# A change to a kernel

A Trainium2 kernel in raw Bass. Each change is traced through the code before it is run; then its result is given, and at the end why.

## The inputs

From the reference program:

~~~python
D_MODEL = 1024
BATCH = 1
SEQ = 256
DEPTH = 2
GRID_W = 64
CTX_LEN = 256
N_MIXERS = 3
EXPAND = 2
E_WIDTH = EXPAND * D_MODEL
HEAD_DIM = 128
N_Q_HEADS = E_WIDTH // HEAD_DIM
N_KV_HEADS = max(1, N_Q_HEADS // 4)
Q_PER_KV = N_Q_HEADS // N_KV_HEADS
KV_WIDTH = N_KV_HEADS * HEAD_DIM
WINDOW = 128
ATTN_BLOCK = 128
ROPE_THETA = 10000.0
S5_GROUP = 16
S5_GROUPS = E_WIDTH // S5_GROUP
S5_STATE = 64
S5_CHUNK = 128
HG_HEAD_DIM = 128
HG_HEADS = E_WIDTH // HG_HEAD_DIM
HG_CHUNK = 64
ATTN_IN = 2 * E_WIDTH + 2 * KV_WIDTH
S5_IN = 2 * E_WIDTH
HG_IN = 5 * E_WIDTH
NORM_EPS = 1e-5
NEG_INF = -1e30
A_GROUPS = 8
A_GROUP_DIM = 64
A_WIDTH = A_GROUPS * A_GROUP_DIM
A_CHUNK = 128
B_HEADS = 8
B_HEAD_DIM = 64
B_WIDTH = B_HEADS * B_HEAD_DIM
B_BRANCHES = ((128, 1), (512, 4), (2048, 16))
B_BLOCK = 128
C_HEADS = 4
C_DK = 128
C_DV = 256
C_GATE_RANK = 16
C_TAU = 16.0
C_CHUNK = 64
D_FF = 2816
CONV_W = 3
EPS = 1e-6
NEG = -1e30
N_EVEN = (DEPTH + 1) // 2
N_ODD = DEPTH // 2
def setup_inputs(seed=0):
    out = dict(first_inputs(seed))
    for name, value in second_inputs(seed + 1).items():
        if name != "x":
            out[name + "_2"] = value
    return out
def setup_inputs(seed=0):
    import zlib
    import numpy as np
    out = dict(_drawn_inputs(seed))
    spreads = {}
    factors = {'ctx': 8.0,
     'c_ctx': 4.273,
     'ada_b': 8.0,
     'attn_sink': 8.0,
     's5_w_in': 3.814,
     's5_lam_re': 64.0,
     's5_lam_im': 64.0,
     's5_log_step': 64.0,
     's5_b_re': 64.0,
     's5_b_im': 64.0,
     's5_c_re': 64.0,
     's5_c_im': 64.0,
     's5_d': 4.176,
     's5_glu_w': 8.0,
     's5_glu_b': 8.0,
     'ev_a_ln_g_2': 3.061,
     'ev_a_ln_b_2': 8.0,
     'ev_q_g_2': 7.619,
     'ev_k_g_2': 7.746,
     'ffn_conv_b_2': 6.837}
    for name, (base, spread) in spreads.items():
        noise = np.random.default_rng([zlib.crc32(name.encode()), seed]).standard_normal(out[name].shape)
        drawn = base * np.exp(spread * noise) if base else spread * noise
        out[name] = jnp.asarray(drawn.astype(out[name].dtype))
    for name, factor in factors.items():
        out[name] = (out[name] * factor).astype(out[name].dtype)
    return out
~~~

## The kernel

This version passes the check below. Parts that the changes do not touch are left out, as marked.

~~~python
from contextlib import ExitStack, contextmanager
import numpy as np
import concourse.bass as bass
from concourse import mybir
F32 = mybir.dt.float32
F32R = mybir.dt.float32r
I32 = mybir.dt.int32
ALU = mybir.AluOpType
ACT = mybir.ActivationFunctionType
AX = mybir.AxisListType.X
P = 128
DM = 1024
KT = DM // P
NL = 256
NC = 256
LT = NL // P
TT = (NL + NC) // P
NTOK = NL + NC
E = 2048
ET = E // P
HD = 128
# ... lines 22 to 24 left out
NW = 512
# ... lines 26 to 30 left out
    def __init__(self, eng, sem, passed=None):
        self.eng, self.sem, self.base, self.k, self.passed = eng, sem, 0, 0, passed
    def run(self, ins):
        ins.then_inc(self.sem, 1)
        self.k += 1
        self.eng.wait_ge(self.sem, self.base + self.k)
        if self.passed is not None:
            self.eng.sem_inc(self.passed, 1)
# ... lines 39 to 47 left out
    def __init__(self, nc, ctx, d):
        self.nc, self.d = nc, d
        sb = lambda name, shape: ctx.enter_context(nc.sbuf_tensor(f"resident_{name}", shape, F32))
        self.ring = sb("ring", [P, 2, KT * NW])
        self.x = sb("x", [P, LT, DM])
        self.ident = sb("ident", [P, P])
        self.modT = sb("modT", [P, 2, 16, 2])
        self.eps = sb("eps", [P, 2])
        self.landed = [ctx.enter_context(nc.semaphore(f"weights_landed{s}")) for s in range(2)]
        many = lambda n, c: [ctx.enter_context(nc.semaphore(f"{n}{s}")) for s in range(c)]
        self.s5_unit_landed, self.s5_w_landed, self.gate_landed = many("s5_unit_landed", 4), many("s5_w_landed", 2), many("gate_landed", 4)
        self.spent = []
        self.used = [0, 0]
    def load(self, eng, slot, src):
        eng.dma_start(self.ring[:, slot, :], src).then_inc(self.landed[slot], 16)
    def tile(self, slot):
        return self.ring[:, slot, :].rearrange("p (k n) -> p k n", k=KT)
def phase(core, name):
    nc = core.nc
    class Ph:
# ... lines 68 to 77 left out
        def sb(s, n, shape, dt=F32):
            return s.ctx.enter_context(nc.sbuf_tensor(f"{name}_{n}", shape, dt))
        def ps(s, n, shape):
            return s.ctx.enter_context(nc.psum_tensor(f"{name}_{n}", shape, F32))
        def sem(s, n):
            s.sems.append(nc.alloc_semaphore(name=f"{name}_{n}"))
            return s.sems[-1]
# ... lines 85 to 87 left out
def prefetch(core, eng, units):
    for s in range(2):
        core.load(eng, s, units[s])
# ... lines 91 to 106 left out
def stream_products(core, pe, groups, halves, ntt, lhs, bank, mm_done, half_used, free, rows=P, after=None):
    def group(g, parity):
        for sem, n in free:
# ... lines 110 to 139 left out
def stream_turns(eng, groups):
    def run(body):
        if groups > 3:
            with eng.Fori(0, groups // 2) as i:
                for parity in range(2):
                    body(i * 2 + parity, parity)
            for g in range(groups // 2 * 2, groups):
                body(g, g % 2)
        else:
            for g in range(groups):
                body(g, g % 2)
# ... lines 151 to 160 stand in the diff
        self.lead_made, self.rest_made, self.x_lead_made, self.x_rest_made = [ph.sem(n) for n in ("lead_made", "rest_made", "x_lead_made", "x_rest_made")]
        self.used = [ph.sem(f"used{j}") for j in range(2)]
        self.landed_before = list(core.used)
        for s in range(2):
            core.used[s] += (groups * halves + 1 - s) // 2
    def loads(self, sp, tiles):
        n = self.groups * self.halves
        if n > 4:
            with sp.Fori(0, (n - 2) // 2) as i:
                for s in range(2):
                    sp.wait_ge(self.rest_made, i * 4 + 2 * (s + 1))
                    self.core.load(sp, s, tiles[i * 2 + 2 + s])
        for u in range(2 + (n - 2) // 2 * 2 if n > 4 else 2, n):
            sp.wait_ge(self.rest_made, 2 * (u - 1))
            self.core.load(sp, u % 2, tiles[u])
    def following(self, sp, tiles):
        sp.wait_ge(self.rest_made, 2 * self.groups * self.halves)
# ... lines 178 to 180 left out
    def lead(self, act, g, parity, h, j, first=False):
        r = self._slot(g, parity, h)
        per = 16 if self.halves == 2 else 8
        act.wait_ge(self.core.landed[r], g * per + (0 if self.halves == 2 else -8 * r) + 16 * (self.landed_before[r] + 1))
        if not first:
            if j == 0:
                act.wait_ge(self.used[0], g * self.halves + h)
            elif h > 0:
# ... lines 189 to 212 stand in the diff
                dve.wait_ge(self.x_lead_made, piece + 1)
                self.core.nc.vector.tensor_tensor(self.lhs[1][:, ks], self.src[:, ks], self.lhs[0][:, ks].bitcast(F32), ALU.subtract).then_inc(self.x_rest_made, 1)
    def _ahead(self, g, parity, final):
        for h in range(1, self.halves):
# ... lines 217 to 221 left out
    def ahead_scalar(self, act, g, parity, final=False):
        for at in self._ahead(g, parity, final):
            self.lead(act, *at)
    def ahead_vector(self, dve, g, parity, final=False):
# ... lines 226 to 237 left out
    def products(self, pe, bank, free, part_wait=None, between=None, unrolled=False):
        nc, last_half = self.core.nc, 2 * self.halves - 1
        def group(g, parity):
            for sem, n in free:
                pe.wait_ge(sem, g * n + 1)
            for half in range(2 * self.halves):
                j = half % 2
                pe.wait_ge(self.rest_made, g * (2 * self.halves) + half + 1)
                if self.src is not None:
                    pe.wait_ge(self.x_rest_made, half + 1)
                for t in range(self.ntt):
                    for k in range(HK):
# ... lines 250 to 256 stand in the diff
                        last.then_inc(self.mm_done, 1)
                if half < last_half:
                    last.then_inc(self.used[j], 1)
                if between is not None and (g, half) == (0, 0):
# ... lines 261 to 272 left out
def modulation(core, xc):
    nc, d = core.nc, core.d
    with phase(core, "ada") as ph:
# ... lines 276 to 279 left out
        ps = [ph.ps(f"ps{s}", [P, 512]) for s in range(2)]
        psT = ph.ps("psT", [P, 64])
        s_in, s_silu, s_const = ph.sem("in"), ph.sem("silu"), ph.sem("const")
        mm_done, mod_done, turned = ph.sem("mm_done"), ph.sem("mod_done"), ph.sem("turned")
# ... lines 284 to 360 left out
    def __init__(self, core, ph, layer, xc, parts, banks, temps):
        self.core, self.layer, self.xc, self.parts, self.banks, self.temps = core, layer, xc, parts, banks, temps
        self.turned, self.lead_made, self.value_made, self.rest_made = [ph.sem("h_" + n) for n in ("turned", "lead_made", "value_made", "rest_made")]
# ... lines 364 to 366 left out
        core = self.core
# ... lines 368 to 401 left out
        ps = [[ph.ps(f"ps{s}{t}", [P, NW]) for t in range(TT)] for s in range(2)]
        mm_done, act_free, dve_free, tables = ph.sem("mm_done"), ph.sem("act_free"), ph.sem("dve_free"), ph.sem("tables")
        steps, silu_done = ph.sem("steps"), ph.sem("silu_done")
        NT = (2 * E + 2 * KVW) // NW
        split = Split(core, ph, NT, 1, TT, mm_done, lhs=hparts)
        spare = ph.sb("spare", [P, DM])
        mod = ModulatedParts(core, ph, 0, xc, hparts, [ps[1][t] for t in range(TT)], [m[:, t, :] for m in (straight, crossed) for t in range(LT)])
        weights = InputWeights(core, ph, 0, W_QKVZ, [core.x[:, s // 2, s % 2 * NW:(s % 2 + 1) * NW] for s in range(4)], [xc[:, s // 2, s % 2 * NW:(s % 2 + 1) * NW] for s in range(4)], [spare[:, s * NW:(s + 1) * NW] for s in range(2)])
# ... lines 410 to 498 left out
        yz = ph.sb("yz", [P, TT, HD])
# ... lines 500 to 517 left out
        weights = InputWeights(core, ph, W_QKVZ, NWB - W_QKVZ, [core.x[:, s // 2, s % 2 * NW:(s % 2 + 1) * NW] for s in range(4)], [xc[:, s // 2, s % 2 * NW:(s % 2 + 1) * NW] for s in range(4)], [spare[:, s * NW:(s + 1) * NW] for s in range(2)])
# ... lines 519 to 683 left out
    for dst, src in more:
        sp.dma_start(dst, src).then_inc(sem, 16)
    return 16 * (len(rows) + len(more))
def residual_normalized(core, name, weights, xs, yzT, following, again):
    nc, d = core.nc, core.d
    n = len(xs)
    with phase(core, name) as ph:
        gate = ph.sb("gate", [P, 2, DM])
        ln_g, ln_b = ph.sb("ln_g", [P, KT]), ph.sb("ln_b", [P, KT])
# ... lines 693 to 696 left out
        ps = [[ph.ps(f"ps{s}{t}", [P, NW]) for t in range(n)] for s in range(2)]
        names = ["mm_done", "rows_ready", "steps", "var_ready", "std_ready", "off_ready", "normed"]
        mm_done, rows_ready, steps, var_ready, std_ready, off_ready, normed = [ph.sem(x) for x in names]
        split = Split(core, ph, 2, 2, n, mm_done, src=yzT)
        quads = EarlyQuads(core, ph)
        more = [(ln_g[:], d["ln_gT"]), (ln_b[:], d["ln_bT"]), *again]
        with ph.block() as block:
# ... lines 704 to 734 left out
            def _(dve):
# ... lines 736 to 744 left out
                def offset(t):
# ... lines 746 to 748 left out
                for s in range(2):
                    split.ahead_vector(dve, s, s, s == 1)
                    for t in range(n):
                        x, r = xs[t]
                        cols = slice(s * NW, (s + 1) * NW)
                        dve.wait_ge(mm_done, s * n + t + 1)
# ... lines 755 to 757 left out
                        if s == 1:
                            v.bn_aggr(mv[:, t, :], stats[:, t]).then_inc(var_ready, 1)
# ... lines 760 to 766 stand in the diff
        gate = ph.sb("gate", [P, 1, DM])
        g_row = ph.sb("g_row", [P, DM])
        b_row = ph.sb("b_row", [P, DM])
        stats = ph.sb("stats", [P, n, 2, 6])
        mv = ph.sb("mv", [P, n, 2])
        rstd = ph.sb("rstd", [P, n])
# ... lines 773 to 779 stand in the diff
            def _(sp):
                residual_rows(core, ph, sp, rows_ready, layer, (0,), gate, more)
                split.loads(sp, d[weights])
                sp.wait_ge(split.rest_made, 2 * split.groups * split.halves)
                following(sp)
# ... lines 785 to 818 left out
SN = E // SG
SS = 64
CH = 8
LC, CC = NL // CH, NC // CH
NCH = LC + CC
CT = E // P
# ... lines 825 to 827 left out
NQ = 4
# ... lines 829 to 851 left out
    loads, b_loaded, steps, to_act, from_act, powers, staged, turned, emptied, stored, bb_made = [ph.sem("tab_" + n) for n in names]
    halves = (slice(0, SS), slice(SS, P))
# ... lines 854 to 875 left out
        bank = banks[n % 2][:].rearrange("p (k c) g -> p k c g", k=2)
# ... lines 877 to 883 left out
        part = lambda c: src[:, c, :].rearrange("p (q g) -> p q g", q=NQ)
# ... lines 885 to 914 left out
        chain = Chain(dve, steps)
# ... lines 916 to 936 left out
        chain.run(v.scalar_tensor_tensor(out=V("r"), in0=V("k"), scalar=-TP1, in1=V("ei"), op0=ALU.mult, op1=ALU.add))
        for part in (TP2, TP3):
# ... lines 939 to 970 left out
        chain, v, half = Chain(dve, bb_made), nc.vector, SN // 2
# ... lines 972 to 986 left out
NWB = SN // WB
W_QKVZ = 36
class InputWeights:
    RING = 4
    def __init__(self, core, ph, first, blocks, b, q, t2):
        self.core, self.first, self.blocks, self.b, self.q, self.t2 = core, first, blocks, b, q, t2
        self.b_in, self.q_in, self.out = [[ph.sem(f"wp_{n}{s}") for s in range(self.RING)] for n in ("b_in", "q_in", "out")]
        self.t2_made, self.scaled, self.made = [ph.sem("wp_" + n) for n in ("t2_made", "scaled", "made")]
    def load(self, sp, n):
        d, s = self.core.d, n % self.RING
        if n >= self.RING:
            sp.wait_ge(self.made, 2 * (n - self.RING + 1))
            sp.wait_ge(self.out[s], 16 * (n // self.RING))
        at = (self.first + n) * WB
        q, b = d["s5_q"], d["s5_bT"]
        for c in range(2):
            sp.dma_start(self.q[s][:, c * WB * P:(c + 1) * WB * P],
                         bass.AP(tensor=q.tensor, offset=q.offset + (c * SN + at) * P, ap=[[2 * SN * P, CH], [0, SG], [1, WB * P]])).then_inc(self.q_in[s], 16)
        sp.dma_start(self.b[s], bass.AP(tensor=b.tensor, offset=b.offset + at * 2 * P,
                                        ap=[[0, CH], [SN * 2 * P, SG], [1, WB * 2 * P]])).then_inc(self.b_in[s], 16)
# ... lines 1007 to 1037 left out
    def __init__(self, core, ph):
        self.core = core
        self.ptab = ph.sb("vp_ptab", [P, CH, 2, QG])
        self.cc = ph.sb("vp_cc", [P, 2, 2, P])
        self.v = [ph.sb(f"vp_v{c}", [P, 4 * P]) for c in range(2)]
        self.tmp = ph.sb("vp_tmp", [P, 4 * P])
        self.tab_in, self.steps, self.made = [ph.sem("vp_" + n) for n in ("tab_in", "steps", "made")]
        self.c_in, self.out = [[ph.sem(f"vp_{n}{s}") for s in range(2)] for n in ("c_in", "out")]
        self.count = SN // 4 - self.FIRST
# ... lines 1047 to 1064 left out
        chain = Chain(pool, self.steps)
# ... lines 1066 to 1099 left out
    for k in range(2):
        s5_weights_load(core, sp, k)
def gate_region(core, u):
# ... lines 1103 to 1109 stand in the diff
    STEPS = CT + OUT + 1
# ... lines 1111 to 1117 stand in the diff
        S = nc.alloc_sbuf_tensor_at("ssm_S", [P, 2, 2, NCH, QG], F32, offset=low)
        t1, t2 = ph.sb("t1", [P, 2, LC // 2, QG]), ph.sb("t2", [P, 2, LC // 2, QG])
        apow = ph.sb("apow", [P, 2, LEVELS, 3, QG])
# ... lines 1121 to 1129 left out
        gb = ph.sb("gb", [P, 4, NL])
# ... lines 1131 to 1138 left out
        sem = ph.sem
        lead_made, rest_made, u_done, u_kept, z_done, z_made = [sem(n) for n in "lead_made rest_made u_done u_kept z_done z_made".split()]
        s_done, s_kept, ul_made, scanned, hs_made, steps = [sem(n) for n in "s_done s_kept ul_made scanned hs_made steps".split()]
        l_done, l_kept, lag0_made, cn_made, v_steps, v_made = [sem(n) for n in "l_done l_kept lag0_made cn_made v_steps v_made".split()]
        y_done, y_kept, turned, g_made, cleared, feed_made = [sem(n) for n in "y_done y_kept turned g_made cleared feed_made".split()]
        u_stored, lag_stored, T_landed, g_stored, z_stored, feed_in = [sem(n) for n in "u_stored lag_stored T_landed g_stored z_stored feed_in".split()]
# ... lines 1145 to 1151 stand in the diff
        units = SsmUnits.at
        is_ct = lambda k: 0 <= k < CT
        lagged = d["lags"]
        def windows(k):
            return bass.AP(tensor=lagged.tensor, offset=lagged.offset + k * SG * CG * LAGW, ap=[[SG, CH], [LAGW, SG * CG], [1, P]])
        with ph.block() as block:
            @block.sync
            def _(sp):
# ... lines 1160 to 1188 left out
                for n in range(STEPS + 1):
# ... lines 1190 to 1197 left out
                    if n == CT + BACK + 1:
                        sp.wait_ge(s_done, 2 * CT)
                        for u in range(2):
                            gate_load(core, sp, u)
                    if is_ct(n - 1):
                        sp.wait_ge(u_kept, n)
                        to = d["u"][n - 1]
                        sp.dma_start(bass.AP(tensor=to.tensor, offset=to.offset, ap=[[CH * NCH, CG], [CG * CH * NCH, SG], [1, CH * NCH]]), us[:]).then_inc(u_stored, 16)
                    done = units(n - 1)
# ... lines 1207 to 1213 stand in the diff
                    if is_ct(kl):
                        sp.wait_ge(lag0_made, 2 * kl + 2)
                        for j in range(4):
                            sp.dma_start(lagged[kl].rearrange("m (q j) w -> j m q w", j=4)[j], lags[32 * j:32 * j + SG]).then_inc(lag_stored, 16)
                        if kl + 2 < CT:
# ... lines 1219 to 1234 left out
                    if kl == 0:
                        sp.wait_ge(spilled, 16)
# ... lines 1237 to 1246 left out
                        sp.wait_ge(v_made, 4 * (k + 1))
                        table_load(k // 4 + 2)
# ... lines 1249 to 1255 stand in the diff
                g = nc.gpsimd
                mod.rests(pool)
# ... lines 1258 to 1262 left out
                for r in range(MADE):
                    k, h, q = r // 2, r % 2, r // 8
                    if r == 2:
                        pool.wait_ge(feed_in, 80)
                        g.tensor_tensor(feed[:], feed[:], mask[:].unsqueeze(1).to_broadcast([P, SN // 4, SG]), ALU.mult).then_inc(feed_made, 1)
# ... lines 1268 to 1380 left out
            def _(act):
                sc = nc.scalar
                def lead(u):
                    act.wait_ge(core.s5_unit_landed[u % 4], 16 * (u // 4 + 1))
                    if u >= 2:
                        act.wait_ge(u_done, min(u - 1, CT))
                        if u - 1 > CT:
                            act.wait_ge(z_done, u - 1 - CT)
                    sc.activation(w_lead[:, u % 2], s5_unit(core, u).rearrange("p (k c) -> p k c", k=KT), ACT.Copy).then_inc(lead_made, 1)
                def negate(k):
# ... lines 1391 to 1393 left out
                    sc.activation(cn[:, k % 2], cc[:, k % 2, 1, :], ACT.Copy, scale=-1.0).then_inc(cn_made, 1)
                lead(0)
                mod.leads(act)
                for n in range(STEPS):
                    k, kl = n - OUT, n - LAG
                    if is_ct(kl):
                        if kl:
                            act.wait_ge(lag_stored, 64 * kl)
                        for q in range(2):
# ... lines 1403 to 1414 stand in the diff
                        if q:
                            act.wait_ge(y_done, k)
                        fw = S[lo, q % 2, :, CC - 1:CC - 1 + LC, :].rearrange("p c s g -> p c g s")
                        bw = S[hi, q % 2, :, CC - 1:CC - 1 + LC, :].rearrange("p c s g -> p c g s")
                        sc.activation(hs[lo], fw, ACT.Copy)
                        sc.activation(hs[hi], bw[:, :, :, ::-1], ACT.Copy).then_inc(hs_made, 1)
# ... lines 1421 to 1433 left out
                    if is_ct(n - BACK):
# ... lines 1435 to 1442 left out
                        for h in range(2):
                            act.wait_ge(s_done, 2 * m + h + 1)
                            gs = slice(at + 4 * h, at + 4 * h + 4)
                            to = lambda rows, steps: S[rows, q % 2, :, steps, gs].rearrange("p c s g -> p c g s")
                            sc.activation(to(lo, slice(0, NCH)), ps_s[h][lo], ACT.Copy)
                            sc.activation(to(hi, slice(0, CC))[:, :, :, ::-1], ps_s[h][hi, :, :, 0:CC], ACT.Copy)
                            sc.activation(to(hi, slice(CC, NCH))[:, :, :, ::-1], ps_s[h][hi, :, :, CC:NCH], ACT.Copy).then_inc(s_kept, 1)
                    if n >= CT:
                        for i, u in enumerate(units(n)):
                            act.wait_ge(z_done, u - CT + 1)
                            if i == 0 and n > CT:
                                act.wait_ge(z_stored, 16 * (n - CT))
                            sc.activation(zb[:, i, :], ps_z[:] if i else ps_u[:, 0:NL], ACT.Silu).then_inc(z_made, 1)
                    if is_ct(k) and k % 2 == 1:
                        h = k % 4 // 2
                        act.wait_ge(y_done, k + 1)
                        if k >= 4:
# ... lines 1460 to 1465 stand in the diff
                v = nc.vector
                def rest(u):
                    dve.wait_ge(lead_made, u + 1)
                    raw = s5_unit(core, u).rearrange("p (k c) -> p k c", k=KT)
                    v.tensor_tensor(w_rest[:, u % 2], raw, w_lead[:, u % 2].bitcast(F32), ALU.subtract).then_inc(rest_made, 1)
                def advance(q, level, first, step, count):
# ... lines 1472 to 1474 left out
                    to = at[:, :, first:stop:step, :] if count > 1 else at[:, :, first:first + 1, :]
# ... lines 1476 to 1482 left out
                def scan(q, part):
# ... lines 1484 to 1497 left out
                    else:
                        advance(q, 1, 33, 4, 8)
                        advance(q, 0, 32, 2, 16)
                        dve.sem_inc(scanned, 1)
                rest(0)
                mod.values(dve)
                for n in range(STEPS):
# ... lines 1505 to 1511 left out
                    for u in units(n + 1):
                        rest(u)
# ... lines 1514 to 1519 stand in the diff
            pe.wait_ge(freed, f - 1)
# ... lines 1521 to 1559 stand in the diff
                pool.wait_ge(x_in, 16)
                pool.wait_ge(rows_in, 32)
                for t in range(LT):
                    chain.run(nc.gpsimd.tensor_tensor(core.x[:, t, :], core.x[:, t, :], g_row[:], ALU.mult))
                    chain.run(nc.gpsimd.tensor_tensor(core.x[:, t, :], core.x[:, t, :], b_row[:], ALU.add))
            @block.tensor
# ... lines 1566 to 1579 stand in the diff
            def _(act):
                def lead(u):
# ... lines 1582 to 1619 stand in the diff
BW = BH * BHD
EV_IN = 2 * AW + 3 * BW
CHD, CDK, CDV = 4, 128, 256
# ... lines 1623 to 1626 left out
CK, CV = CHD * CDK, CHD * CDV
FF = 2816
FT = FF // P
def rms_transposes(core, name, g_cols, hT):
    nc, d = core.nc, core.d
    with phase(core, name) as ph:
# ... lines 1633 to 1636 left out
        ps = [ph.ps(f"ps{b}", [P, NL]) for b in range(4)]
        loaded, squared, std_ready, steps, xn_ready, turned, freed = [ph.sem(n) for n in "loaded squared std_ready steps xn_ready turned freed".split()]
# ... lines 1639 to 1667 left out
def project(core, name, weights, tiles, hT, dst, funcs, following, extra=None):
    nc, d = core.nc, core.d
    with phase(core, name) as ph:
        ps = [[ph.ps(f"ps{s}{t}", [P, NW]) for t in range(LT)] for s in range(2)]
        mm_done, freed = ph.sem("mm_done"), ph.sem("freed")
# ... lines 1673 to 1676 left out
        split = Split(core, ph, tiles, 1, LT, mm_done, src=hT)
# ... lines 1678 to 1721 left out
        ps = [[ph.ps(f"ps{s}{t}", [P, NW]) for t in range(LT)] for s in range(2)]
        mm_done, added = ph.sem("mm_done"), ph.sem("added")
        split = Split(core, ph, 2, 1, LT, mm_done, src=mixT)
# ... lines 1725 to 1747 left out
        g_row, b_row = ph.sb("g_row", [P, AW]), ph.sb("b_row", [P, AW])
# ... lines 1749 to 1752 left out
        ps = [ph.ps(f"ps{t}", [P, AW]) for t in range(LT)]
        ps_t = [ph.ps(f"ps_t{s}", [P, NL]) for s in range(2)]
        loads, steps, var, std, vn, mixed, a_done, turned, freed, masked = [ph.sem(n) for n in "loads steps var std vn mixed a_done turned freed masked".split()]
# ... lines 1756 to 1941 left out
        g_row = ph.sb("g_row", [P, CDV])
# ... lines 1943 to 1946 left out
        qt, kt_, ks = ph.sb("qt", [P, LT, CK]), ph.sb("kt", [P, LT, CK]), ph.sb("ks", [P, LT, CK])
# ... lines 1948 to 2025 left out
                    dve.sem_inc(S["xs"], 1)
# ... lines 2027 to 2112 left out
        ps = [[ph.ps(f"ps{s}{f}", [P, 2, NL]) for f in range(2)] for s in range(2)]
        acc = [[ph.ps(f"acc{t}{n}", [P, NW]) for n in range(2)] for t in range(LT)]
        w_part = [ph.sb(n, [P, 2, KT, NL], F32R) for n in ("w_lead", "w_rest")]
        x_part = [ph.sb(n, [P, KT, NL], F32R) for n in ("x_lead", "x_rest")]
        wd_part = [[ph.sb(f"wd_{n}{s}", [P, 2, DM], F32R) for n in ("lead", "rest")] for s in range(2)]
        a_part = [[ph.sb(f"a_{n}{s}", [P, 2, NL], F32R) for n in ("lead", "rest")] for s in range(2)]
# ... lines 2119 to 2121 left out
        loads, gu_done, conv_done, silu_done, a_made, down_done, steps, added = [ph.sem(n) for n in names]
# ... lines 2123 to 2125 left out
        raw = lambda s, m: core.ring[:, s, :].rearrange("p (m k n) -> p m k n", m=2, k=KT)[:, m]
        HU = (NU - 3) // 2
        weights = d[f"ffn_gu{layer}"]
# ... lines 2129 to 2267 left out
def build(nc, d, out, start=0):
# ... lines 2269 to 2272 left out
    with ExitStack() as ctx:
        core = Core(nc, ctx, d)
        def within(stack, n, shape, dt=F32, side="left"):
            return stack.enter_context(nc.sbuf_tensor(n, shape, dt, side=side))
        latent = [(core.x[:, t, :], 0) for t in range(LT)]
        with ExitStack() as first:
            with ExitStack() as mem:
                xc = within(mem, "xc", [P, LT, DM])
                low = nc.sbuf_base - 4 * LT * DM
                modulation(core, xc)
                context = [(xc[:, t, :], 1) for t in range(LT)]
                with ExitStack() as heads, ExitStack() as outputs:
                    q, z = [within(heads, n, [P, TT, E], side="right") for n in "qz"]
                    kn, v = [within(heads, n, [P, TT, KVW], side="right") for n in ("kn", "v")]
                    with ExitStack() as inner:
                        hparts = [within(inner, n, [P, KT, NTOK], F32R) for n in ("h_lead", "h_rest")]
                        attention_projection(core, hparts, q, kn, v, z, xc)
                    yzT = within(outputs, "yzT", [P, ET, NTOK])
                    with ExitStack() as inner:
                        kT, work = within(inner, "kT", [P, KVH, NTOK]), within(inner, "work", [P, KT - 1, NTOK])
                        attention(core, q, kn, v, z, kT, work, yzT, xc)
                    heads.close()
# ... lines 2295 to 2306 stand in the diff
            with ExitStack() as mem:
                rms_transposes(core, "hm0", d["norm_mix_g"][0], hT)
                zz = within(mem, "zz0", [P, LT, EV_IN])
                project(core, "evin", "ev_w_in", EV_IN // NW, hT, zz, [(ACT.Gelu, 2), (ACT.Copy, 3)], "ev_w_out")
# ... lines 2311 to 2325 left out
def tiles_of(w, halves=1):
# ... lines 2327 to 2379 left out
    o["w_out1"] = tiles_of(a["w_out"][1][order], 2)
# ... lines 2381 to 2384 left out
    o["ev_w_in"], o["ev_w_out"] = tiles_of(a["ev_w_in_2"][0]), tiles_of(a["ev_w_out_2"][0])
# ... lines 2386 to 2414 left out
~~~

## The check

Each version is built for the chip and then run in the instruction-level simulator with its race detector on. The run must end, and the outputs must be finite and agree with the reference within bounds. A version can fail by a data race, a semaphore race, a deadlock, NaN or inf, wrong values, a read of memory that it has not written, or a refusal by the build. The simulator fills memory that was never written with NaN and refuses most reads of bytes that still belong to an earlier tile. The race detector takes semaphore waits and drains, with what follows from them, as order. Queue order serves between TensorE's matmuls and transposes, except in the row-tile case below; on another engine it does not order a compute instruction's write after an earlier compute instruction's read, whatever the distance. It also counts as data races, when nothing orders them, two engines on one PSUM bank and 32-partition quadrant, reads included; two matmuls from different row tiles of one tiling mode into one bank and quadrant; and two Pool instructions in which different Q7 cores both read or both write the same 16 partitions, the cores being counted from each operand's start partition. A wait on an engine's compute instruction covers its earlier compute instructions. Most reads of SBUF or PSUM bytes last written under another tensor's name are refused, padding included.

## Change 1, to the kernel above

~~~diff
--- before.py
+++ after.py
@@ -151,10 +151,12 @@
     return run
 HK = KT // 2
 class Split:
-    def __init__(self, core, ph, groups, halves, ntt, mm_done, src=None, lhs=None):
+    def __init__(self, core, ph, groups, halves, ntt, mm_done, src=None, lhs=None, slots=None, begun=False):
         self.core, self.groups, self.halves, self.ntt, self.mm_done, self.src = core, groups, halves, ntt, mm_done, src
         part = lambda name, shape: ph.sb(name, shape, F32R)
-        self.w = [part("w_lead", [P, 2, HK, NW]), part("w_rest", [P, 2, HK, NW])]
+        if slots is None:
+            slots = [[w[:, j] for j in range(2)] for w in (part("w_lead", [P, 2, HK, NW]), part("w_rest", [P, 2, HK, NW]))]
+        self.w, self.begun = slots, begun
         if src is not None:
             lhs = [part("x_lead", [P, halves * KT, ntt * P]), part("x_rest", [P, halves * KT, ntt * P])]
         self.lhs = lhs
@@ -189,24 +191,28 @@
                 act.wait_ge(self.used[1], g * (self.halves - 1) + h)
             else:
                 act.wait_ge(self.mm_done, g * self.ntt)
-        self.core.nc.scalar.activation(self.w[0][:, j], self.core.tile(r)[:, j * HK:(j + 1) * HK, :], ACT.Copy).then_inc(self.lead_made, 1)
+        self.core.nc.scalar.activation(self.w[0][j], self.core.tile(r)[:, j * HK:(j + 1) * HK, :], ACT.Copy).then_inc(self.lead_made, 1)
     def rest(self, dve, g, parity, h, j):
         dve.wait_ge(self.lead_made, g * (2 * self.halves) + 2 * h + j + 1)
         r = self._slot(g, parity, h)
-        self.core.nc.vector.tensor_tensor(self.w[1][:, j], self.core.tile(r)[:, j * HK:(j + 1) * HK, :], self.w[0][:, j].bitcast(F32),
+        self.core.nc.vector.tensor_tensor(self.w[1][j], self.core.tile(r)[:, j * HK:(j + 1) * HK, :], self.w[0][j].bitcast(F32),
                                           ALU.subtract).then_inc(self.rest_made, 1)
     def _x_pieces(self):
         return range(2 * self.halves) if self.src is not None else ()
     def start_scalar(self, act):
         for piece in range(2 * self.halves):
-            if piece < 2:
+            if piece == 0 and self.begun:
+                act.sem_inc(self.lead_made, 1)
+            elif piece < 2:
                 self.lead(act, 0, 0, 0, piece, first=True)
             if self.src is not None:
                 ks = slice(piece * HK, (piece + 1) * HK)
                 self.core.nc.scalar.activation(self.lhs[0][:, ks], self.src[:, ks], ACT.Copy).then_inc(self.x_lead_made, 1)
     def start_vector(self, dve):
         for piece in range(2 * self.halves):
-            if piece < 2:
+            if piece == 0 and self.begun:
+                dve.sem_inc(self.rest_made, 1)
+            elif piece < 2:
                 self.rest(dve, 0, 0, 0, piece)
             if self.src is not None:
                 ks = slice(piece * HK, (piece + 1) * HK)
@@ -250,7 +256,7 @@
                         if part_wait is not None and t == 0 and g == 0:
                             part_wait(half * HK + k)
                         for x, w in ((0, 0), (0, 1), (1, 0)):
-                            last = nc.tensor.matmul(bank(parity, t), self.lhs[x][:, half * HK + k, t * P:(t + 1) * P], self.w[w][:, j, k, :],
+                            last = nc.tensor.matmul(bank(parity, t), self.lhs[x][:, half * HK + k, t * P:(t + 1) * P], self.w[w][j][:, k, :],
                                                     start=(half, k, x, w) == (0, 0, 0, 0),
                                                     stop=(half, k, x) == (last_half, HK - 1, 1))
                     if half == last_half:
@@ -760,7 +766,7 @@
                             if t:
                                 offset(t - 1)
                 offset(n - 1)
-def residual_norm(core, name, layer, weights, xs, yzT, following):
+def residual_norm(core, name, layer, weights, xs, y_parts, following, slots):
     nc, d = core.nc, core.d
     n = len(xs)
     with phase(core, name) as ph:
@@ -773,7 +779,7 @@
         ps = [[ph.ps(f"ps{s}{t}", [P, NW]) for t in range(n)] for s in range(2)]
         names = ["mm_done", "rows_ready", "steps", "var_ready", "std_ready"]
         mm_done, rows_ready, steps, var_ready, std_ready = [ph.sem(x) for x in names]
-        split = Split(core, ph, 2, 2, n, mm_done, src=yzT)
+        split = Split(core, ph, 2, 2, n, mm_done, lhs=y_parts, slots=slots)
         more = [(g_row[:], d["ln_g"][layer:layer + 1, :].to_broadcast([P, DM])), (b_row[:], d["ln_b"][layer:layer + 1, :].to_broadcast([P, DM]))]
         with ph.block() as block:
             @block.sync
@@ -1103,7 +1109,7 @@
     return core.ring[:, 1 - u % 4 // 2, (u % 2) * ET * P:(u % 2 + 1) * ET * P]
 def gate_load(core, sp, u):
     sp.dma_start(gate_region(core, u), core.d["s5_glu_w"][u]).then_inc(core.gate_landed[u % 4], 16)
-def s5_mixer(core, hparts, xc, low):
+def s5_mixer(core, hparts, xc, low, wparts):
     nc, d = core.nc, core.d
     BACK, LAG, OUT = 2, 9, 10
     RING = 6
@@ -1111,7 +1117,10 @@
     lo, hi = slice(0, SS), slice(SS, P)
     with phase(core, "ssm") as ph:
         rest_of_S = ph.sb("rest_of_S", [P, 2 * 2 * NCH * QG - LT * DM])
-        w_lead, w_rest = [ph.sb(n, [P, 2, KT, P], F32R) for n in ("w_lead", "w_rest")]
+        w_lead, w_rest = [m[:].rearrange("p (s k c) -> p s k c", s=2, k=KT) for m in wparts]
+        gate_lead, gate_rest = [m[:].rearrange("p (k c) -> p k c", k=ET) for m in wparts]
+        gT = nc.alloc_sbuf_tensor_at("ssm_gT", [P, ET, NL], F32, offset=low)
+        g_parts = [m[:].rearrange("p k n -> p (k n)").rearrange("p (k n) -> p k n", k=ET) for m in hparts]
         us = ph.sb("us", [P, CH, NCH])
         ub = [ph.sb(f"ub{s}", [P, CG, NCH]) for s in range(3)]
         ul = ph.sb("ul", [P, 9, CG, LC])
@@ -1145,7 +1154,7 @@
         ub_landed = [sem(f"ub_landed{s}") for s in range(3)]
         b_landed, c_landed, tables, apow_in, V_landed = [[sem(f"{n}{s}") for s in range(2)] for n in ("b_landed", "c_landed", "tables", "apow_in", "V_landed")]
         MADE = EarlyQuads.FIRST
-        spilled = sem("spilled")
+        spilled, g_in, g_lead_made, g_rest_made, gate_lead_made, gate_rest_made = [sem(n) for n in "spilled g_in g_lead_made g_rest_made gate_lead_made gate_rest_made".split()]
         mod = ModulatedParts(core, ph, 1, xc, hparts, [m[:].rearrange(o) for m, o in ((ps_s[0], "p c g n -> p (c g n)"), (ps_s[1], "p c g n -> p (c g n)"),
                                                                                       (ps_y[0], "p g n -> p (g n)"), (ps_y[1], "p g n -> p (g n)"))],
                              [t.rearrange("p c s g -> p (c s g)")[:, i * NTOK:(i + 1) * NTOK] for t in (t1, t2) for i in range(2)])
@@ -1207,7 +1216,12 @@
                     if done and done[0] >= CT:
                         sp.wait_ge(z_made, done[-1] - CT + 1)
                         sp.dma_start(d["z"][done[0] - CT:done[-1] - CT + 1].rearrange("u p n -> p u n"), zb[:]).then_inc(z_stored, 16)
-                    if k >= 5 and (k - 1) % 4 == 0:
+                    if k == 10:
+                        sp.wait_ge(hs_made, 3)
+                        for q in range(2):
+                            sp.wait_ge(g_stored, 16 * (q + 1))
+                            sp.dma_start(gT[:, 4 * q:4 * q + 4, :], d["g"][4 * q:4 * q + 4].rearrange("j p n -> p j n")).then_inc(g_in, 16)
+                    if k in (5, 9):
                         q = (k - 5) // 4
                         sp.wait_ge(g_made, 2 * (q + 1))
                         sp.dma_start(d["g"][4 * q:4 * q + 4].rearrange("j p n -> p j n"), gb[:]).then_inc(g_stored, 16)
@@ -1249,7 +1263,6 @@
                 sp.wait_ge(rest_made, SsmUnits.UNITS)
                 for u in range(2, 4):
                     gate_load(core, sp, u)
-                sp.wait_ge(g_stored, 16 * NQ)
                 sp.wait_ge(z_stored, 16 * (CT // 2))
             @block.gpsimd
             def _(pool):
@@ -1403,12 +1416,15 @@
                             act.wait_ge(l_done, 2 * kl + q + 1)
                             sc.activation(lags[:, q, :], ps_l[q][:], ACT.Copy).then_inc(l_kept, 1)
                     if k >= 4 and k % 4 == 0:
-                        if k > 4:
-                            act.wait_ge(g_stored, 16 * (k // 4 - 1))
+                        if k == 8:
+                            act.wait_ge(g_stored, 16)
+                        if k > 8:
+                            act.wait_ge(hs_made, 3)
                         for h in range(2):
                             act.wait_ge(turned, k - 4 + h + 3)
                             src = ps_y[h][:].rearrange("p a b -> p (a b)").rearrange("p (j t c) -> p j t c", j=2, t=CH)
-                            sc.activation(gb[:, h::2, :].rearrange("p j (c t) -> p j t c", t=CH), src, ACT.Copy).then_inc(g_made, 1)
+                            to = gb[:, h::2, :] if k <= 8 else gT[:, k - 4 + h:k:2, :]
+                            sc.activation(to.rearrange("p j (c t) -> p j t c", t=CH), src, ACT.Copy).then_inc(g_made, 1)
                     if is_ct(k) and k % 4 == 0:
                         q = k // 4
                         act.wait_ge(scanned, q + 1)
@@ -1460,6 +1476,14 @@
                             act.wait_ge(turned, k // 4 * 4)
                         sc.activation(yv[:, :, 4 * SG * h:4 * SG * (h + 1)].rearrange("p t (g n) -> p g t n", g=4), ps_y[h][:].rearrange("p g (t n) -> p g t n", t=CH),
                                       ACT.Gelu_apprx_tanh).then_inc(y_kept, 1)
+                    if k == CT - 2:
+                        act.wait_ge(z_done, CT)
+                        act.wait_ge(core.gate_landed[0], 16)
+                        sc.activation(gate_lead, gate_region(core, 0).rearrange("p (k c) -> p k c", k=ET), ACT.Copy).then_inc(gate_lead_made, 1)
+                        for q in range(3):
+                            act.wait_ge(g_in, 32)
+                            act.wait_ge(g_made, 6)
+                            sc.activation(g_parts[0][:, 4 * q:4 * q + 4], gT[:, 4 * q:4 * q + 4], ACT.Copy).then_inc(g_lead_made, 1)
             @block.vector
             def _(dve):
                 chain = Chain(dve, steps)
@@ -1514,6 +1538,12 @@
                     at = n - BACK - 4
                     if is_ct(at):
                         scan(at // 4, at % 4)
+                dve.wait_ge(gate_lead_made, 1)
+                v.tensor_tensor(gate_rest, gate_region(core, 0).rearrange("p (k c) -> p k c", k=ET), gate_lead.bitcast(F32), ALU.subtract).then_inc(gate_rest_made, 1)
+                for q in range(3):
+                    ks = slice(4 * q, 4 * q + 4)
+                    dve.wait_ge(g_lead_made, q + 1)
+                    v.tensor_tensor(g_parts[1][:, ks], gT[:, ks], g_parts[0][:, ks].bitcast(F32), ALU.subtract).then_inc(g_rest_made, 1)
 def turn_tiles(pe, nc, src, bank, ident, tiles, turned, freed):
     for f in range(tiles):
         if f >= 2:
@@ -1521,39 +1551,40 @@
         for t in range(LT):
             last = nc.tensor.transpose(bank(f)[:, t * P:(t + 1) * P], src(t, f), ident)
         last.then_inc(turned, 1)
-def s5_gate(core, yzT):
+def s5_gate(core, gT, parts, wparts, y_parts):
     nc, d = core.nc, core.d
     with phase(core, "glu") as ph:
-        gT = ph.sb("gT", [P, ET, NL])
-        parts = [ph.sb(n, [P, ET, NL], F32R) for n in ("g_lead", "g_rest")]
-        w_lead, w_rest = [ph.sb(n, [P, 2, ET, P], F32R) for n in ("w_lead", "w_rest")]
+        parts = [m[:].rearrange("p k n -> p (k n)").rearrange("p (k n) -> p k n", k=ET) for m in parts]
+        w_lead, w_rest = [[m[:].rearrange("p (k c) -> p k c", k=ET) for m in wparts[i]] for i in range(2)]
         zT = ph.sb("zT", [P, ET, NL])
         bias = ph.sb("bias", [P, ET])
         sg = ph.sb("sg", [P, 2, NL])
+        yz = ph.sb("yz", [P, 2, NL])
         g_row, b_row = ph.sb("g_row", [P, DM]), ph.sb("b_row", [P, DM])
-        rows_in, x_steps = ph.sem("rows_in"), ph.sem("x_steps")
         ps = [ph.ps(f"ps{s}", [P, NL]) for s in range(2)]
-        names = "z_in bias_in lead_made rest_made g_lead_made g_rest_made mm_done sig gated steps x_in".split()
-        z_in, bias_in, lead_made, rest_made, g_lead_made, g_rest_made, mm_done, sig, gated, steps, x_in = [ph.sem(n) for n in names]
-        g_in = [ph.sem(f"g_in{h}") for h in range(4)]
+        names = "z_in bias_in lead_made rest_made g_lead_made g_rest_made mm_done sig gated steps x_in rows_in x_steps y_lead_made y_rest_made out_lead out_rest".split()
+        (z_in, bias_in, lead_made, rest_made, g_lead_made, g_rest_made, mm_done, sig, gated, steps, x_in, rows_in, x_steps, y_lead_made, y_rest_made,
+         out_lead, out_rest) = [ph.sem(n) for n in names]
         HT = ET // 4
+        late = slice(3 * HT, ET)
         raw = lambda u: gate_region(core, u).rearrange("p (k c) -> p k c", k=ET)
+        next_w = [m[:].rearrange("p (k c) -> p k c", k=HK) for m in (wparts[0][0], wparts[1][0])]
         with ph.block() as block:
             @block.sync
             def _(sp):
-                for h in range(4):
-                    ks = slice(h * HT, (h + 1) * HT)
-                    sp.dma_start(gT[:, ks, :], d["g"][ks].rearrange("k p n -> p k n")).then_inc(g_in[h], 16)
                 sp.dma_start(bias[:], d["s5_glu_b"]).then_inc(bias_in, 16)
                 sp.dma_start(zT[:], d["z"].rearrange("k p n -> p k n")).then_inc(z_in, 16)
-                sp.dma_start(core.x[:], d["x1"]).then_inc(x_in, 16)
-                sp.dma_start(g_row[:], d["ln_g"][0:1, :].to_broadcast([P, DM])).then_inc(rows_in, 16)
-                sp.dma_start(b_row[:], d["ln_b"][0:1, :].to_broadcast([P, DM])).then_inc(rows_in, 16)
                 for u in range(4, ET):
-                    sp.wait_ge(rest_made, u - 3)
+                    sp.wait_ge(rest_made, u - 4)
                     gate_load(core, sp, u)
-                sp.wait_ge(rest_made, ET)
-                prefetch(core, sp, d["w_out1"])
+                    if u == 4:
+                        sp.dma_start(core.x[:], d["x1"]).then_inc(x_in, 16)
+                        sp.dma_start(g_row[:], d["ln_g"][0:1, :].to_broadcast([P, DM])).then_inc(rows_in, 16)
+                        sp.dma_start(b_row[:], d["ln_b"][0:1, :].to_broadcast([P, DM])).then_inc(rows_in, 16)
+                sp.wait_ge(rest_made, ET - 3)
+                core.load(sp, 1, d["w_out1"][1])
+                sp.wait_ge(rest_made, ET - 1)
+                core.load(sp, 0, d["w_out1"][0])
             @block.gpsimd
             def _(pool):
                 chain = Chain(pool, x_steps)
@@ -1566,14 +1597,15 @@
             def _(pe):
                 for u in range(ET):
                     s = u % 2
-                    pe.wait_ge(rest_made, u + 1)
+                    if u:
+                        pe.wait_ge(rest_made, u)
                     if u >= 2:
                         pe.wait_ge(sig, u - 1)
                     for k in range(ET):
-                        if u == 0 and k % HT == 0:
-                            pe.wait_ge(g_rest_made, k // HT + 1)
+                        if u == 0 and k == 3 * HT:
+                            pe.wait_ge(g_rest_made, 1)
                         for w, x in ((w_lead, 0), (w_lead, 1), (w_rest, 0)):
-                            last = nc.tensor.matmul(ps[s][:], w[:, s, k, :], parts[x][:, k, :], start=k == 0 and x == 0 and w is w_lead,
+                            last = nc.tensor.matmul(ps[s][:], w[s][:, k, :], parts[x][:, k, :], start=k == 0 and x == 0 and w is w_lead,
                                                     stop=k == ET - 1 and w is w_rest)
                     last.then_inc(mm_done, 1)
             @block.scalar
@@ -1582,38 +1614,49 @@
                     act.wait_ge(core.gate_landed[u % 4], 16 * (u // 4 + 1))
                     if u >= 2:
                         act.wait_ge(mm_done, u - 1)
-                    nc.scalar.activation(w_lead[:, u % 2], raw(u), ACT.Copy).then_inc(lead_made, 1)
-                lead(0)
-                for h in range(4):
-                    act.wait_ge(g_in[h], 16)
-                    ks = slice(h * HT, (h + 1) * HT)
-                    nc.scalar.activation(parts[0][:, ks], gT[:, ks], ACT.Copy).then_inc(g_lead_made, 1)
+                    nc.scalar.activation(w_lead[u % 2], raw(u), ACT.Copy).then_inc(lead_made, 1)
+                def y_lead(u):
+                    act.wait_ge(gated, u + 1)
+                    nc.scalar.activation(y_parts[0][:, u, :], yz[:, u % 2], ACT.Copy).then_inc(y_lead_made, 1)
+                nc.scalar.activation(parts[0][:, late], gT[:, late], ACT.Copy).then_inc(g_lead_made, 1)
+                lead(1)
                 act.wait_ge(bias_in, 16)
                 for u in range(ET):
-                    if u + 1 < ET:
+                    if 0 < u < ET - 1:
                         lead(u + 1)
                     act.wait_ge(mm_done, u + 1)
                     if u >= 2:
                         act.wait_ge(gated, u - 1)
                     nc.scalar.activation(sg[:, u % 2], ps[u % 2][:], ACT.Sigmoid, bias=bias[:, u:u + 1]).then_inc(sig, 1)
+                    if u:
+                        y_lead(u - 1)
+                y_lead(ET - 1)
             @block.vector
             def _(dve):
                 chain = Chain(dve, steps)
+                v = nc.vector
                 def rest(u):
-                    dve.wait_ge(lead_made, u + 1)
-                    nc.vector.tensor_tensor(w_rest[:, u % 2], raw(u), w_lead[:, u % 2].bitcast(F32), ALU.subtract).then_inc(rest_made, 1)
-                rest(0)
-                for h in range(4):
-                    dve.wait_ge(g_lead_made, h + 1)
-                    ks = slice(h * HT, (h + 1) * HT)
-                    nc.vector.tensor_tensor(parts[1][:, ks], gT[:, ks], parts[0][:, ks].bitcast(F32), ALU.subtract).then_inc(g_rest_made, 1)
+                    dve.wait_ge(lead_made, u)
+                    v.tensor_tensor(w_rest[u % 2], raw(u), w_lead[u % 2].bitcast(F32), ALU.subtract).then_inc(rest_made, 1)
+                def y_rest(u):
+                    dve.wait_ge(y_lead_made, u + 1)
+                    v.tensor_tensor(y_parts[1][:, u, :], yz[:, u % 2], y_parts[0][:, u, :].bitcast(F32), ALU.subtract).then_inc(y_rest_made, 1)
+                dve.wait_ge(g_lead_made, 1)
+                v.tensor_tensor(parts[1][:, late], gT[:, late], parts[0][:, late].bitcast(F32), ALU.subtract).then_inc(g_rest_made, 1)
+                rest(1)
                 dve.wait_ge(z_in, 16)
                 for u in range(ET):
-                    if u + 1 < ET:
+                    if 0 < u < ET - 1:
                         rest(u + 1)
                     dve.wait_ge(sig, u + 1)
-                    chain.run(nc.vector.tensor_tensor(sg[:, u % 2], sg[:, u % 2], gT[:, u, :], ALU.mult))
-                    nc.vector.tensor_tensor(yzT[:, u, :], sg[:, u % 2], zT[:, u, :], ALU.mult).then_inc(gated, 1)
+                    chain.run(v.tensor_tensor(sg[:, u % 2], sg[:, u % 2], gT[:, u, :], ALU.mult))
+                    if u >= 2:
+                        dve.wait_ge(y_lead_made, u - 1)
+                        dve.wait_ge(y_rest_made, u - 1)
+                    v.tensor_tensor(yz[:, u % 2], sg[:, u % 2], zT[:, u, :], ALU.mult).then_inc(gated, 1)
+                    if u:
+                        y_rest(u - 1)
+                y_rest(ET - 1)
 AW = 512
 AG, AGD = 8, 64
 BH, BHD = 8, 64
@@ -2295,12 +2338,17 @@
                     rows_of = lambda m: m.rearrange("(t p) n -> p t n", p=P)
                     residual_normalized(core, "out0", "w_out0", latent + context, yzT, lambda sp: s5_prefetch(core, sp),
                                         again=((core.x[:], rows_of(d["x"])), (xc[:], rows_of(d["ctx"]))))
+                wparts = [within(first, n, [P, HK * NW], F32R, side="right") for n in ("w0_lead", "w0_rest")]
                 hparts = [within(first, n, [P, KT, NTOK], F32R, side="right") for n in ("h1_lead", "h1_rest")]
-                s5_mixer(core, hparts, xc, low)
-        with ExitStack() as second:
-            yzT = within(second, "yzT1", [P, ET, NL])
-            s5_gate(core, yzT)
-            residual_norm(core, "out1", 1, "w_out1", latent, yzT, lambda sp: prefetch(core, sp, d["ev_w_in"]))
+                s5_mixer(core, hparts, xc, low, wparts)
+            gT = within(first, "gT", [P, ET, NL])
+            assert nc.sbuf_base == low + 4 * ET * NL
+            late = [within(first, n, [P, HK * NW], F32R) for n in ("w1_lead", "w1_rest")]
+            y_parts = [within(first, n, [P, ET, NL], F32R) for n in ("y1_lead", "y1_rest")]
+            slots = [[wparts[i], late[i]] for i in range(2)]
+            s5_gate(core, gT, hparts, slots, y_parts)
+            residual_norm(core, "out1", 1, "w_out1", latent, y_parts, lambda sp: prefetch(core, sp, d["ev_w_in"]),
+                          [[m[:].rearrange("p (k n) -> p k n", k=HK) for m in w] for w in slots])
         with ExitStack() as third:
             hT = within(third, "hT2", [P, KT, NL])
             mixT = within(third, "mixT", [P, KT, NL])
~~~

### Trace

1. The hunks, in order.
- `Split.__init__`: optional `slots` and `begun`; `self.w` becomes nested lists.
- `lead`, `rest`, `products`: `[:, j]` becomes `[j]`; the `begun` branches are added.
- `residual_norm`: takes `lhs=y_parts, slots=slots`, no `src`.
- `s5_mixer`: `w_lead`, `w_rest`, `gate_lead`, `gate_rest` are views of `wparts`; `ssm_gT` is placed at `low`; `g_parts` views `hparts`; five semaphores are added.
- Sync queue: at `k == 10` two DMAs go from `d["g"]` into `ssm_gT` on `g_in`; stores happen only at k = 5, 9; the final `g_stored` wait is removed.
- ScalarE: for k > 8 the copies go to `ssm_gT`; at k = 14 come the gate lead and three g leads.
- VectorE tail: the gate rest and three g rests.
- `s5_gate`: `gT` is passed in and its four loads are removed; `yz` and the y leads and rests are new; counts shift by one; the ring prefetch is split.
- `build`: `wparts`, `late`, `y_parts`, a new tensor `"gT"`, and an assert.

2. Split. No caller passes `begun`, so both new branches are dead. Default slots index the same bytes as before. `slots` for `out1` are [P, 4, 512] F32R. `lhs=y_parts` is [P, 16, 256], which equals halves·KT = 16 and ntt·P = 256. With `src` None the `x_rest_made` waits drop out, and `y_parts` are complete at the end of the earlier phase. The shapes agree.

3. Views in `s5_mixer`. `wparts` holds 4·512 = 2048 elements. (s=2, k=8) gives c = 128, and k=16 gives c = 128. `hparts` holds 8·512 = 4096 = 16·256. All of these divide evenly.

4. Bytes at `low`. `ssm_gT` covers 16·256·4 = 16384 bytes, 1024 per row. CH = 8 gives LC = CC = 32 and NCH = 64. `ptab` uses QG, which is defined in lines left out. Four quarters of SN = 128 point to QG = 32, so `S` is 2·2·64·32·4 = 32768 bytes and its second axis (`q % 2`) has 16384 bytes per index. On that count `ssm_gT` overlays `S[:, 0]` exactly. Is slot 0 dead before `ssm_gT` is written? Slot 0 serves q = 0 and q = 2, and its last printed reader is the `hs` copy at k = 8, which brings `hs_made` to 3.
- The sync queue has `sp.wait_ge(hs_made, 3)` before the DMAs.
- ScalarE has `act.wait_ge(hs_made, 3)` at k = 12 and 16.
- The scan of q = 2 precedes through `act.wait_ge(scanned, q + 1)`.
- The k = 12 copy reads `S[:, 1]`, a separate range.
The overlay is ordered on every printed access.

5. `g_stored` and `g_in`. The store at k = 5 waits `g_made` ≥ 2 and raises `g_stored` to 16. ScalarE at k = 8 waits 16 before rewriting `gb`. The store at k = 9 waits `g_made` ≥ 4, which follows that wait, so the two increments are ordered. At k = 10 the waits are 16 and then 32, and the latter replaces the removed final wait. `g_in` is waited only at 32, the full count of both DMAs. The counts close.

6. The direct copies. At k = 12, h = 0 gives `gT[:, 8:12:2]` = rows 8, 10, and h = 1 gives rows 9, 11. At k = 16 the rows are 12 to 15. STEPS = 16 + 10 + 1 = 27, so k reaches 16. `g_made` is 6 after k = 12 and 8 after k = 16. The k = 14 block reads rows 0 to 11 after `g_in` ≥ 32 and `g_made` ≥ 6, which covers all twelve.

7. The k = 14 block overwrites `wparts[0]` and `hparts[0]`. `act.wait_ge(z_done, CT)` covers the last projection matmul, and a wait on an engine's compute instruction covers its earlier compute instructions. VectorE's reads of `w_lead` fed those matmuls through waits in lines left out. `gate_landed[0]` is loaded at n = 19 and needed at n = 24. Can this wait close a cycle? The schedule `SsmUnits.at` is left out. The sync DMAs at k = 10 need only ScalarE's work up to k = 9, so no printed line forms a loop. The VectorE tail waits `gate_lead_made` and `g_lead_made` ≥ q + 1, and these are ordered.

8. Who writes `"gT"` under that name? `build` has `gT = within(first, "gT", [P, ET, NL])` and asserts that it lies at `low`. The assert reads `low + 16384`, which holds if `sbuf_base` returns to `low` when `mem` closes. The bytes at `low` were last written through `nc.alloc_sbuf_tensor_at("ssm_gT", ...)`: rows 0 to 7 by DMA and rows 8 to 15 by ScalarE copies. In `s5_gate` the removed block `sp.dma_start(gT[:, ks, :], d["g"][ks]...)` was the only writer of `gT`, and nothing replaces it. The first ScalarE instruction of the phase is `nc.scalar.activation(parts[0][:, late], gT[:, late], ACT.Copy)`, with `late` = 12:16 and no wait before it. It reads through the tensor `"gT"` bytes last written under `"ssm_gT"`. The check refuses such a read. The later `gT[:, u, :]` reads on VectorE fail in the same way, whatever the schedule.

9. The rest of `s5_gate`, briefly.
- Unit 0's lead and rest come from the mixer under the same tensors `wparts` and `hparts`, so those names match.
- `lead(u)` raises `lead_made` to u, `rest(u)` waits u, and TensorE waits `rest_made` ≥ u.
- `gate_load(4)` waits `rest_made` ≥ 0; region 0 was last read in the previous phase. u = 5 waits 1 and u = 15 waits 11, the rest of unit 11.
- `gate_landed[0]` gets its second 16 after the mixer's wait at 16, with the phase end between them.
- Ring slot 1 holds u % 4 = 0, 1, last unit 13, matched by `ET - 3`. Slot 0 ends with unit 15, matched by `ET - 1`.
- `yz[:, u % 2]` is rewritten after `y_lead_made` and `y_rest_made` ≥ u − 1. `y_rest(u − 2)` was issued in trip u − 1.
- Cycle test: ScalarE trip u runs `y_lead(u − 1)` needing `gated` ≥ u, from VectorE trip u − 1, which needs `sig` ≥ u, already raised. VectorE's `rest(u + 1)` needs a lead issued at the start of ScalarE trip u. Nothing blocks.

10. Space. In the mixer, 16 KiB of `wparts` replaces 16 KiB of phase tensors. For `s5_gate`: residents about 41 KiB, right side 48 KiB, `gT` 16, `late` 16, `y_parts` 32, `zT` 16, rows and small tiles 12, about 181 KiB in all. `out1` drops its 48 KiB of parts. The mixer's total cannot be formed, but it does not grow.

11. Weighing. The waits, counts and overlays in the mixer close on the printed lines, and the build constraints appear met. The read in step 8 is certain on every schedule and is the first instruction of ScalarE in `s5_gate`. A race on the overlay from unprinted `S` accesses, or a failed assert, would come earlier but has no printed support. The forecast is a refused read of bytes written under another tensor's name.

Verdict before the run: it reads memory that it has not written, or goes out of bounds (chance of passing: 12 in 100).

### Result

The version read memory that it had not written, or went out of bounds.

~~~text
RuntimeError: Attempt to read data for sbuf tensor gT (id: 120) accessed memory that's potentially conflicting with
  - ssm_gT_5220 (line 1122, 
~~~

## Trying a fix

Step 8 found this fault. The message's `gT` (id 120) is the tensor that `build` allocates; `ssm_gT_5220`, line 1122, is the mixer's `alloc_sbuf_tensor_at`. The gate must read through the writing handle, while the `build` allocation only keeps the room reserved.

~~~diff
--- before.py
+++ after.py
@@ -1545,4 +1545,5 @@
                     dve.wait_ge(g_lead_made, q + 1)
                     v.tensor_tensor(g_parts[1][:, ks], gT[:, ks], g_parts[0][:, ks].bitcast(F32), ALU.subtract).then_inc(g_rest_made, 1)
+    return gT
 def turn_tiles(pe, nc, src, bank, ident, tiles, turned, freed):
     for f in range(tiles):
@@ -2341,6 +2342,6 @@
                 wparts = [within(first, n, [P, HK * NW], F32R, side="right") for n in ("w0_lead", "w0_rest")]
                 hparts = [within(first, n, [P, KT, NTOK], F32R, side="right") for n in ("h1_lead", "h1_rest")]
-                s5_mixer(core, hparts, xc, low, wparts)
-            gT = within(first, "gT", [P, ET, NL])
+                gT = s5_mixer(core, hparts, xc, low, wparts)
+            within(first, "gT", [P, ET, NL])
             assert nc.sbuf_base == low + 4 * ET * NL
             late = [within(first, n, [P, HK * NW], F32R) for n in ("w1_lead", "w1_rest")]
~~~

Every `gT` read in `s5_gate` now goes through the handle that wrote all 16 rows, and the reservation still keeps `w1_lead` and the tensors after it off those bytes. No count or space total changes. The remaining risks are a handle that cannot be used after the `ssm` phase closes, and a race or wrong value that the refused read hid. The printed waits close, so a pass is likely. Chance of passing: 84 in 100.

The patched version passed the check.

The pass confirms the naming cause, since `build`'s allocation now only reserves room. Addresses, instructions and waits are those of the failing version, so the patch quiets the check (not run on a chip). It gives up no overlap. The try's "handle that cannot be used after the `ssm` phase closes" did not come about.

## Why change 1 failed

The deciding rule comes from the check's description: most reads of SBUF or PSUM bytes last written under another tensor's name are refused, even when both names cover the same address. Before the change, `s5_gate` filled its own `gT` with four loads from `d["g"]`, so writer and reader shared a tensor. The assert puts both names on one address, so a chip would likely read the intended values: only the checker objects.

The trace in hindsight. The forecast of the trace was right, and step 8 decided it by asking who writes `"gT"` under that name. One number is false: in step 10, `out1` drops 64 KiB of parts, not 48 (`w_lead`, `w_rest`, `x_lead` and `x_rest` are 16 KiB each); the verdict does not rest on it. Step 4 rested on a guess, QG = 32, and steps 7, 9 and 10 on left-out lines (`SsmUnits.at`, the phase end, the mixer's total). The first result settles the assert of step 11 and the space of step 10, since the version was built and run. The patched version, with the same bytes at `low` and the same waits, settles that the overlay of `S` carries no race that the check sees. No second fault appeared behind the first.

To carry over. When a load that filled a tensor is removed because an earlier phase now leaves the data in SBUF, check that the earlier writes and the later reads go through the same tensor handle; two allocations at one address do not count as one tensor for the check.
